# A change to a kernel

A Trainium2 kernel in raw Bass for eight cores. Each change is traced through the code before it is run; then its result is given, and at the end why.

## The inputs

From the reference program:

~~~python
D_MODEL = 1024
BATCH = 8
SEQ = 8192
DEPTH = 1
EPS = 1e-6
D_FF = 2816
A_WIDTH = 1024
A_GROUPS = 8
A_GROUP_DIM = A_WIDTH // A_GROUPS
A_CHUNK = 128
B_HEADS = 4
B_KEY_DIM = D_MODEL // 2
B_VAL_DIM = D_MODEL
B_HEAD_K = B_KEY_DIM // B_HEADS
B_HEAD_V = B_VAL_DIM // B_HEADS
B_GATE_RANK = 16
B_GATE_TAU = 16.0
B_CHUNK = 64
IN_SIZES = (A_WIDTH, A_WIDTH,
            B_KEY_DIM, B_KEY_DIM,
            B_VAL_DIM, B_VAL_DIM,
            B_GATE_RANK,
            2 * D_MODEL)
D_IN = sum(IN_SIZES)
kernel_name = "hybrid_gmlp_gla_macaron_block"
def setup_inputs(seed: int = 0) -> dict:
    key = jax.random.key(seed)
    ks = iter(jax.random.split(key, 32))
    L = DEPTH
    def w(shape, fan_in):
        return jax.random.normal(next(ks), shape, jnp.float32) * fan_in ** -0.5
    def gain(shape):
        return 1.0 + 0.1 * jax.random.normal(next(ks), shape, jnp.float32)
    def small(shape, scale):
        return scale * jax.random.normal(next(ks), shape, jnp.float32)
    return {
        "x": jax.random.normal(next(ks), (BATCH, SEQ, D_MODEL), jnp.float32),
        "ffn1_norm": gain((L, D_MODEL)),
        "ffn1_w_in": w((L, D_MODEL, 2 * D_FF), D_MODEL),
        "ffn1_w_out": w((L, D_FF, D_MODEL), D_FF),
        "mix_norm": gain((L, D_MODEL)),
        "w_in": w((L, D_MODEL, D_IN), D_MODEL),
        "b_gate": small((L, 2 * D_MODEL), 0.1),
        "a_ln_gain": gain((L, A_WIDTH)),
        "a_ln_bias": small((L, A_WIDTH), 0.02),
        "a_w_s": w((L, A_GROUPS, A_CHUNK, A_CHUNK), A_CHUNK),
        "a_b_s": gain((L, A_GROUPS, A_CHUNK)),
        "b_w_alpha": w((L, B_GATE_RANK, B_KEY_DIM), B_GATE_RANK),
        "b_b_alpha": small((L, B_KEY_DIM), 0.5),
        "b_head_norm": gain((L, B_HEADS, B_HEAD_V)),
        "w_proj_a": w((L, A_WIDTH, D_MODEL), A_WIDTH),
        "w_proj_b": w((L, B_VAL_DIM, D_MODEL), B_VAL_DIM),
        "w_o": w((L, D_MODEL, D_MODEL), D_MODEL),
        "ffn2_norm": gain((L, D_MODEL)),
        "ffn2_w_in": w((L, D_MODEL, 2 * D_FF), D_MODEL),
        "ffn2_w_out": w((L, D_FF, D_MODEL), D_FF),
        "final_norm": gain((D_MODEL,)),
    }
~~~

## The kernel

This version passes the check below. Parts that the changes do not touch are left out, as marked.

~~~python
import bisect
import numpy as np
from contextlib import ExitStack
import concourse.bass as bass
import concourse.mybir as mybir
from concourse.bass_utils import run_bass_kernel_spmd
F32 = mybir.dt.float32
BF16 = mybir.dt.bfloat16
AF = mybir.ActivationFunctionType
ALU = mybir.AluOpType
D = 1024
DFF = 2816
NF = DFF // 128
T = 512
# ... lines 15 to 19 left out
NRING = 5
# ... lines 21 to 31 left out
class Op:
    __slots__ = ("eng", "fn", "deps", "idx", "signal", "sigidx", "dma", "sem", "semval",
                 "cost", "lat", "tab", "dcost", "order", "start", "end", "alloc", "pts", "prio")
class Prog:
    ENGS = ("pe", "act", "dve", "pool", "sp")
    SEM_NS = 90
    AHEAD = {"pe": 200, "act": 30, "dve": 30, "pool": 30, "sp": 400}
# ... lines 39 to 44 left out
    def add(self, eng, fn, reads=(), writes=(), dma_sem=None, cost=100, lat=0, tab=None, dcost=0,
            alloc=(), after=(), prio=None):
        i = len(self.ops)
        deps = set(after)
        for k in reads:
            w = self.lw.get(k)
            if w is not None:
                deps.add(w)
        for k in writes:
            w = self.lw.get(k)
            if w is not None:
                deps.add(w)
            r = self.rd.get(k)
            if r:
                deps.update(r)
        for k in writes:
            self.lw[k] = i
            self.rd[k] = []
        for k in reads:
            if k in self.rd:
                self.rd[k].append(i)
            else:
                self.rd[k] = [i]
        deps.discard(i)
        op = Op()
        op.eng, op.fn, op.deps, op.idx = eng, fn, deps, i
        op.signal, op.sigidx = False, -1
        op.dma = dma_sem is not None
        op.sem, op.semval = dma_sem, 0
        op.cost, op.lat, op.tab, op.dcost = cost, lat, tab, dcost
        op.order = -1
        op.start = op.end = 0
        op.alloc = list(alloc)
        op.pts = {k for k in list(reads) + list(writes) if isinstance(k, PT)}
        op.prio = i if prio is None else prio
        for p in op.pts:
            p.ops.append(i)
            p.left += 1
        self.ops.append(op)
        return i
    def schedule(self):
        ops = self.ops
        n = len(ops)
        succ = [[] for _ in range(n)]
        left = [0] * n
        for op in ops:
            left[op.idx] = len(op.deps)
            for d in op.deps:
                succ[d].append(op.idx)
# ... lines 94 to 113 left out
        allocs = [h for h in heads if ops[h[1]].alloc]
# ... lines 115 to 118 left out
        while done < n:
# ... lines 120 to 127 left out
            for e in self.ENGS:
                if e in cache:
                    pick = cache[e]
                else:
# ... lines 132 to 136 left out
                    for pr, j in ready[e]:
                        if pr > cap and (e != "pool" or not ops[j].dma or pr > edge + self.DMA_AHEAD):
                            continue
                        s, banks = max(t, rt[j]), None
                        if e == "pe":
                            k = len(ops[j].alloc)
# ... lines 143 to 145 left out
                            if k:
                                s, banks = max(s, fb[k + spare - 1][0]), [b for _, b in fb[:k]]
# ... lines 148 to 160 left out
            for p, b in zip(op.alloc, banks or ()):
# ... lines 162 to 172 left out
            if op.dma:
# ... lines 174 to 179 left out
            order[e].append(op)
# ... lines 181 to 196 left out
    def finalize(self):
        ops = self.ops
        self.schedule()
        for e in self.ENGS:
            for op in self.order[e]:
                if op.dma:
# ... lines 203 to 205 left out
        for op in ops:
            keep = set()
            for d in op.deps:
# ... lines 209 to 211 left out
                keep.add(d)
# ... lines 213 to 217 left out
        seen = {e: {x: 0 for x in self.ENGS} for e in self.ENGS}
        clock = {}
        for op in self.seq:
            known = seen[op.eng]
            need = {}
            keep = set()
            for d in sorted(op.deps, key=lambda i: -pos[i]):
                o = ops[d]
                if o.dma:
                    keep.add(d)
# ... lines 228 to 232 left out
            for e, (v, d) in need.items():
                if any(clock[d2].get(e, 0) >= v for e2, (v2, d2) in need.items() if e2 != e):
                    continue
                keep.add(d)
# ... lines 237 to 241 left out
            for d in keep:
                if not ops[d].dma:
                    ops[d].signal = True
            c = dict(known)
            if not op.dma:
# ... lines 247 to 255 left out
    def emit(self, nc, es):
# ... lines 257 to 259 left out
        for e in self.ENGS:
            n = self.sig_cnt[e] // EPOCH + 1
            eng_sems[e] = [es.enter_context(nc.semaphore(f"e_{e}_{k}")) for k in range(n)]
        dma_sems = {name: es.enter_context(nc.semaphore(f"d_{name}")) for name in self.dma_cnt}
        block = es.enter_context(nc.Block())
        def run(engname, e):
            waited = {}
            table = None
            tail = {op.sem for op in self.order["sp"][-2:]}
# ... lines 269 to 273 left out
            for k, op in enumerate(self.order[engname]):
                if engname == "sp" and k == len(self.order["sp"]) - 2:
                    close([name for name in self.dma_cnt if name not in tail])
                need = {}
                for d in op.deps:
                    o = ops[d]
                    if o.dma:
# ... lines 281 to 299 left out
                if op.dma:
# ... lines 301 to 303 left out
            if engname == "sp":
                close(list(self.dma_cnt))
        @block.tensor
        def _(e):
            run("pe", e)
        @block.scalar
        def _(e):
            run("act", e)
        @block.vector
        def _(e):
            run("dve", e)
        @block.gpsimd
        def _(e):
            run("pool", e)
        @block.sync
        def _(e):
            run("sp", e)
# ... lines 321 to 325 left out
def build_nc(n_tok=SEQ):
    assert n_tok % T == 0
    n_pass = n_tok // T
# ... lines 329 to 331 left out
    def dram_in(name, shape):
        return nc.dram_tensor(name, list(shape), F32, kind="ExternalInput").ap()
    x_d = dram_in("x", (n_pass, 8, 128, T))
    w_src = {
        "f1i": dram_in("w_f1i", (11, 128, 4096)),
# ... lines 337 to 341 left out
    wst2_d = dram_in("w_f1s", (2, 4, 128, 1024))
    walr_d = dram_in("walr", (128, 256))
    cols_d = dram_in("cols", (128, 96))
# ... lines 345 to 348 left out
    y_d = nc.dram_tensor("y", [n_pass, 8, 128, T], F32, kind="ExternalOutput").ap()
    x2_d = nc.dram_tensor("s_x2", [8, 128, T], F32, kind="Internal").ap()
    w_scr = {k: nc.dram_tensor("s_" + k, list(v.shape[:-1]) + [v.shape[-1] + 64], BF16,
                               kind="Internal").ap()[:, :, 0:v.shape[-1]] for k, v in w_src.items()}
    def sb(name, shape, dt):
        return es.enter_context(nc.sbuf_tensor("sb_" + name, list(shape), dt))
    layout = [("x0", 16), ("x1", 16), ("h0", 8), ("h1", 8), ("B", 22), ("u", 8), ("mt", 8), ("vb", 8),
# ... lines 356 to 363 left out
    class Buf:
        def __init__(self, start, dt, chunk, shift=0):
            self.g, self.dt, self.n = at_g[start] + shift if isinstance(start, str) else start, dt, chunk
            self.size = chunk * (4 if dt is F32 else 2) // 1024
        def ap(self, c=0, k=1):
            if self.dt is F32:
                o = self.g * 256 + c * self.n
                return arena[:, o:o + k * self.n]
            o = self.g * 512 + c * self.n
            return arena_b[:, o:o + k * self.n]
        def key(self, c=0, k=1):
            a = self.g + c * self.size
            return [("A", i) for i in range(a, a + k * self.size)]
    X = [Buf("x0", F32, T), Buf("x1", F32, T), Buf("EE", F32, T)]
    H = [Buf("h0", BF16, T), Buf("h1", BF16, T), Buf("u", BF16, T, 44)]
    BB = [Buf("B", BF16, T), Buf("u", BF16, T), Buf("u", BF16, T, 22)]
    XR = Buf("u", F32, T, 44)
    WST = [Buf("u", F32, 1024, 22), Buf("EE", F32, 1024)]
    TMP = Buf("B", F32, T, 16)
    G = Buf("B", F32, 1024)
    Gh = Buf("B", F32, 512)
    U = Buf("u", BF16, T)
    MT = Buf("mt", BF16, T)
    V = Buf("vb", BF16, 512)
    OGT = Buf("og", BF16, T)
    EE = Buf("EE", F32, T)
    OG = Buf("EE", BF16, 1024)
    AT = Buf("at", F32, T)
    SQ = Buf("sq", F32, T)
    ACC = Buf("acc", F32, T)
    SQB = Buf("sqb", BF16, T)
    SQ0, SQ1 = Buf("u", BF16, T), Buf("u", F32, T, 8)
    ALR = Buf("alr", BF16, T)
    RS = [Buf("rstd", F32, T), Buf("tabA", F32, T), Buf("tabA", F32, T, 2)]
    RH = Buf("h1", F32, T, 6)
# ... lines 399 to 403 left out
    RING = [Buf(at_g["ring"] + 8 * i, BF16, 4096) for i in range(NRING)]
# ... lines 405 to 408 left out
    ones_b = sb("ones_b", (128, 128), BF16)
    smask = sb("smask", (128, T), F32)
    cols = sb("cols", (128, 96), F32)
# ... lines 412 to 414 left out
    CN_F1, CN_MX, CN_F2, CN_FIN, CN_BG, CN_HG = 0, 8, 16, 24, 32, 48
# ... lines 416 to 426 left out
    def pa(p, a=0, z=512):
        return ps[p.bank][:, a:z]
# ... lines 429 to 439 left out
    def pe(items, reads, writes, n=512, start=True, stop=True, alloc=(), after=()):
        items = [(o, list(pp)) for o, pp in items]
        k = sum(len(pp) for _, pp in items)
        def fn(e):
            ins = None
            for o, pp in items:
                m = len(pp)
                oa = o()
                for i, (l, r) in enumerate(pp):
                    ins = e.matmul(oa, l, r, start=start and i == 0, stop=stop and i == m - 1)
            return ins
        return P.add("pe", fn, reads, writes, cost=c_mm(n, k), lat=PE_LAT, alloc=alloc, after=after)
    def act(fn, reads, writes, n=512, k=1, tab=None, cost=None, after=()):
        return P.add("act", fn, reads, writes, cost=cost or c_act(n, k), lat=75, tab=tab, after=after)
    def dve(fn, reads, writes, n=512, k=1, fast=1, after=()):
        return P.add("dve", fn, reads, writes, cost=c_dve(n, k, fast), lat=90, after=after)
    def pool(fn, reads, writes, cost):
        return P.add("pool", fn, reads, writes, cost=cost, lat=60)
    DMA_PLAIN, DMA_CAST = 1 / 335.0, 1 / 280.0
    def dma(eng, out, in_, reads, writes, sem, nbytes, cast=False, after=()):
        return P.add(eng, lambda e: e.dma_start(out=out, in_=in_), reads, writes, dma_sem=sem,
                     cost=550 if eng == "pool" else 60, dcost=nbytes * (DMA_CAST if cast else DMA_PLAIN),
                     after=after)
    bg = []
    def step(n=1):
        for _ in range(min(n, len(bg))):
# ... lines 466 to 468 left out
    seen = set()
    casts = []
    def next_slot():
        slot = state["wcnt"] % NRING
        state["wcnt"] += 1
        return slot
    def stream(kind, j, after=(), dst=None, store=True):
        src, scr = w_src[kind][j], w_scr[kind][j]
        n = src.shape[-1]
        slot = next_slot() if dst is None else None
        buf, q = (RING[slot], f"{slot}") if dst is None else (dst, f"e{dst.g}")
        d = buf.ap()[:, 0:n]
        if (kind, j) not in seen:
            seen.add((kind, j))
            dma("pool", d, src, [], buf.key(), f"wc{q}", 128 * n * 4, cast=True, after=after)
            if store:
                dma("sp", scr, d, buf.key(), [("scr", kind, j)], f"ws{q}", 128 * n * 2)
        else:
            dma("sp", d, scr, [("scr", kind, j), ("scr", kind, j, 0)], buf.key(), f"w{q}", 128 * n * 2, after=after)
        return slot if dst is None else dst
    def stream_staged(kind, j, hook=None, at=1):
        slot = next_slot()
        loads = []
        del casts[:]
        seen.add((kind, j))
        for g in range(4):
            loads.append(dma("sp", WST[j].ap(g), wst2_d[j, g], [], WST[j].key(g),
                             f"wst{j}{g}", 524288))
            kk = Buf(RING[slot].g, BF16, 1024).key(g)
            casts.append(act(lambda e, g=g: e.copy(out=RING[slot].ap()[:, g * 1024:(g + 1) * 1024], in_=WST[j].ap(g)),
                             WST[j].key(g), kk, n=1024))
            if g == at and hook:
                hook()
        return slot, loads
    def store_w(slot, kind, j, after=()):
        dma("sp", w_scr[kind][j], RING[slot].ap(), RING[slot].key(), [("scr", kind, j)], f"ws{slot}", 1048576,
            after=after)
    def convert(name, after):
        i = MW[name]
        seen.add(("mw", i))
        dma("pool", w_scr["mw"][i], w_src["mw"][i], [], [("scr", "mw", i)], f"cv{i}", 2097152, cast=True, after=after)
    def convert_p(j, after):
        i = MW[f"p{j}"]
        seen.add(("mw", i))
# ... lines 513 to 515 left out
        dma("pool", scr[:, 0:2048], src[:, 0:2048], [], [("scr", "mw", i, 0)], f"pc{j}", 1048576, cast=True,
            after=after)
        dma("sp", pst.ap(), src[:, 2048:4096], [], pst.key(), f"ps{j % 2}", 1048576, after=after if j < 2 else ())
        for kc in range(8):
            act(lambda e, kc=kc: e.activation(
                out=half.ap()[:, kc * 256:(kc + 1) * 256], in_=pst.ap()[:, kc * 256:(kc + 1) * 256],
                func=AF.Copy, scale=cols[:, CN_HG + kc:CN_HG + kc + 1]),
                pst.key() + [("cols",)], half.key(), n=256)
        dma("sp", scr[:, 2048:4096], half.ap(), half.key(), [("scr", "mw", i)], f"pw{j % 2}", 524288)
    def stream_p(j):
        i = MW[f"p{j}"]
        slot = next_slot()
        seen.add(("mw", i))
        src = w_src["mw"][i]
        half = Buf(RING[slot].g, BF16, 2048)
        pst = Buf("B", F32, 2048, 8 * (j % 2))
        dma("pool", half.ap(0), src[:, 0:2048], [], half.key(0), f"pc{slot}", 1048576, cast=True,
            after=state["hold"])
        dma("sp", pst.ap(), src[:, 2048:4096], [], pst.key(), f"ps{j % 2}", 1048576, after=state["hold"])
        def scale(e):
            ins = None
            for kc in range(8):
                ins = e.tensor_scalar(out=half.ap(1)[:, kc * 256:(kc + 1) * 256],
                                      in0=pst.ap()[:, kc * 256:(kc + 1) * 256],
                                      scalar1=cols[:, CN_HG + kc:CN_HG + kc + 1], scalar2=1.0,
# ... lines 541 to 545 left out
    def mws(name):
        new = ("mw", MW[name]) not in seen
        if name[0] == "p":
            slot = stream_p(int(name[1])) if new else stream("mw", MW[name])
            return slot, RING[slot].ap().rearrange("p (g k n) -> p g k n", g=2, k=8)
        slot = stream("mw", MW[name], after=state["hold"] if new and name != "g0" else ())
        return slot, wview(slot, 8, 512)
    def wview(slot, k, n):
        return RING[slot].ap()[:, 0:k * n].rearrange("p (k n) -> p k n", k=k)
    def v(fn, r, w, n=512):
        return dve(fn, r, w, n=n)
    def setup0():
        v(lambda e: e.memset(ones_b[:], 1.0), [], [("ones",)])
        v(lambda e: e.memset(negh, -0.5), [], [("negh",)], n=8)
        v(lambda e: e.memset(neg16, -0.5), [], [("negh",)], n=16)
        act(lambda e: e.activation(out=small[:, 176:180], in_=negh, func=AF.Exp), [("negh",)], [("warm",)],
            n=4, tab=TAB_EXP)
    def setup():
# ... lines 564 to 569 left out
        dma("sp", u_st, umask_d, [], k_u, "c2", 65536)
        dma("sp", walr_st, walr_d, [], k_w, "c3", 131072)
        dma("sp", wal_st, wal_d, [], k_wal, "c4", 262144)
        dma("sp", wst_st, wst_d, [], k_ws, "c5", 524288)
        dma("sp", bs_st, bs_d, [], k_bs, "c6", 524288)
# ... lines 575 to 608 left out
        for part in range(3):
# ... lines 610 to 612 left out
            for half in range(2):
                pe([(lambda p=pp[half]: pa(p), [(ones_b[:], hi[:, half * 512:(half + 1) * 512])])],
                   [("ones",)] + k_hi, [pp[half]], start=part == 0, stop=part == 2,
                   alloc=[pp[half]] if part == 0 else ())
        def tabf(e):
            ins = None
            for g in range(8):
                ins = e.scalar_tensor_tensor(
                    out=TABA.ap()[:, g * 128:(g + 1) * 128], in0=pa(pp[g // 4], (g % 4) * 128, (g % 4 + 1) * 128),
                    scalar=cols[:, CN_LB + g:CN_LB + g + 1], in1=bs_st[:, g * 128:(g + 1) * 128],
                    op0=ALU.mult, op1=ALU.add)
# ... lines 624 to 628 left out
    NSETS = [([0, 1, 2, 3], ACC), ([0, 1], ACC), ([2], Buf("sq", F32, T, 6)), (range(7), ACC)]
    def norm_sq(b, c, ns=0, quick=False, after=(), late=()):
        tiles, acc = NSETS[ns]
        i = tiles[c % len(tiles)]
        buf = SQ1 if ns == 3 else SQ
        sq, ksq = (acc.ap(), acc.key()) if c == 0 else (buf.ap(i), buf.key(i))
        act(lambda e: e.activation(out=sq, in_=X[b].ap(c), func=AF.Square), X[b].key(c), ksq, after=after)
        if c > 0:
            o, ko = (SQB.ap(), SQB.key()) if c == 7 and quick else (acc.ap(), acc.key())
            dve(lambda e: e.tensor_tensor(out=o, in0=acc.ap(), in1=sq, op=ALU.add), acc.key() + ksq, ko, after=late)
# ... lines 639 to 643 left out
    def norm_head(r=0, ns=0, quick=False):
        if not quick:
            acc = NSETS[ns][1]
            dve(lambda e: e.tensor_reduce(out=nrm[:, 0:16], in_=acc.ap().rearrange("p (b t) -> p b t", t=32),
                                          axis=mybir.AxisListType.X, op=ALU.add, apply_transpose=True),
# ... lines 649 to 655 left out
            dve(lambda e: e.tensor_reduce(out=nrm[0:32, 64:80],
                                          in_=nrm[0:32, 0:64].rearrange("p (q b) -> p b q", q=4),
                                          axis=mybir.AxisListType.X, op=ALU.add),
                [("nrm", 0), ("nrm", 1)], [("nrm", 2)], n=64)
            sm = nrm[0:32, 64:80]
            pool(lambda e: e.tensor_scalar(out=sm, in0=sm, scalar1=1.0 / D, scalar2=EPS, op0=ALU.mult, op1=ALU.add),
# ... lines 662 to 674 left out
        pe([(lambda: pa(p), [(ones_b[:], SQB.ap())])], [("ones",)] + SQB.key(), [p], alloc=[p])
        rstd_of(p, r)
    def norm_finish(b, cn, hb=None, r=0, ns=0, quick=False):
        def one(c):
            src = X[b].ap(c)
            dst, key = (src, X[b].key(c)) if hb is None else (H[hb].ap(c), H[hb].key(c))
            dve(lambda e: e.scalar_tensor_tensor(
                out=dst, in0=src, scalar=cols[:, cn + c:cn + c + 1], in1=RS[r].ap(), op0=ALU.mult, op1=ALU.mult),
                X[b].key(c) + RS[r].key() + [("cols",)], key, n=560)
        return [lambda: norm_head(r, ns, quick)] + [lambda c=c: one(c) for c in range(8)]
    def raw_in(b, cn, hb, c, eng):
        g = cols[:, cn + c:cn + c + 1]
        if eng == "act":
            act(lambda e: e.activation(out=H[hb].ap(c), in_=X[b].ap(c), func=AF.Copy, scale=g),
                X[b].key(c) + [("cols",)], H[hb].key(c), n=560)
        else:
            return dve(lambda e: e.tensor_scalar(out=H[hb].ap(c), in0=X[b].ap(c), scalar1=g, scalar2=1.0,
                                                 op0=ALU.mult, op1=ALU.mult),
                       X[b].key(c) + [("cols",)], H[hb].key(c), fast=1.7)
    def load_x(p, b=None, src=None, after=(), cc=range(8), q="sp"):
        b = p % 2 if b is None else b
        last = None
        for c in cc:
            s_ = x_d[p, c] if src is None else src[c]
            last = dma(q, X[b].ap(c), s_, [] if src is None else [("x2s", c)], X[b].key(c), f"x{b}{c}",
                       128 * T * 4, after=after)
        return last
    def store_y(p, c, after=()):
        b = p % 2
        dma("sp", y_d[p, c], X[b].ap(c), X[b].key(c), [("y", b, c)], f"y{b}{c}", 128 * T * 4, after=after)
    def dense(p, pairs, wkeys, keys, cuts=None):
        cuts = [0] + list(cuts or []) + [len(pairs)]
        for a, z in zip(cuts[:-1], cuts[1:]):
            kk = [k for x in keys[a:z] for k in x]
            last = pe([(lambda a=a, z=z: pa(p), pairs[a:z])], wkeys + kk, [p], start=a == 0, stop=z == len(pairs),
                      alloc=[p] if a == 0 else ())
        return last
    def HK(hb):
        return [H[hb].key(c) for c in range(8)]
    def ffn_evict(ba, bb, B, c, r, late=False):
        i = next_at()
        if r is None:
            act(lambda e: e.activation(out=AT.ap(i), in_=pa(ba), func=AF.Silu), [ba], AT.key(i), tab=TAB_SILU)
            dve(lambda e: e.tensor_tensor(out=B.ap(c), in0=pa(bb), in1=AT.ap(i), op=ALU.mult),
                [bb] + AT.key(i), B.key(c))
            return
        dve(lambda e: e.tensor_tensor(out=AT.ap(i), in0=pa(ba), in1=RS[r].ap(), op=ALU.mult),
            [ba] + RS[r].key(), AT.key(i))
        act(lambda e: e.activation(out=AT.ap(i), in_=AT.ap(i), func=AF.Silu), AT.key(i), AT.key(i), tab=TAB_SILU)
        if late:
            dve(lambda e: e.tensor_tensor(out=B.ap(c), in0=pa(bb), in1=AT.ap(i), op=ALU.mult),
                [bb] + AT.key(i), B.key(c))
            return
        i2 = next_at()
        dve(lambda e: e.tensor_tensor(out=AT.ap(i2), in0=pa(bb), in1=RS[r].ap(), op=ALU.mult),
            [bb] + RS[r].key(), AT.key(i2))
        dve(lambda e: e.tensor_tensor(out=B.ap(c), in0=AT.ap(i), in1=AT.ap(i2), op=ALU.mult),
            AT.key(i) + AT.key(i2), B.key(c))
    def ffn_in(hb, slot, j, B, r=None, late=False):
        W = RING[slot].ap().rearrange("p (g k n) -> p g k n", g=4, k=8)
        wk = Buf(RING[slot].g, BF16, 1024)
        last = None
        for jj in range(2):
            tiles = []
            for g in (2 * jj, 2 * jj + 1):
                p = PT()
                last = dense(p, [(W[:, g, kc, :], H[hb].ap(kc)) for kc in range(8)], wk.key(g), HK(hb))
                tiles.append(p)
# ... lines 743 to 757 stand in the diff
        return last
    def ffn_row(slot, m, B, cut=True):
        W = slot.ap()[:, 0:NF * 128].rearrange("p (k n) -> p k n", k=NF)
        p = PT()
        last = dense(p, [(W[:, kc, :], B.ap(kc)) for kc in range(NF)], slot.key(), [B.key(c) for c in range(NF)],
                     ((14, 18, 20, 21) if m == 0 else (18,) if m == 1 else None) if cut else None)
        return p, last
    def ffn_out(b, slot, m, B, ns=0, quick=False, scale=None):
        p, last = ffn_row(RING[slot], m, B, ns == 0)
        if scale is not None:
            dve(lambda e: e.tensor_tensor(out=pa(p), in0=pa(p), in1=scale.ap(), op=ALU.mult), [p] + scale.key(), [p])
        dve(lambda e: e.scalar_tensor_tensor(
            out=X[b].ap(m), in0=pa(p), scalar=0.5, in1=X[b].ap(m), op0=ALU.mult, op1=ALU.add),
            [p] + X[b].key(m), X[b].key(m))
        norm_sq(b, m, ns, quick)
        return last
    def ffn_out2(slot, m, B):
        i = m % 4
        dma("sp", XR.ap(i), x_d[2, m], [], XR.key(i), f"xr{i}", 262144)
        p, last = ffn_row(RING[slot], m, B, False)
        dve(lambda e: e.scalar_tensor_tensor(
            out=XR.ap(i), in0=pa(p), scalar=0.5, in1=XR.ap(i), op0=ALU.mult, op1=ALU.add),
            [p] + XR.key(i), XR.key(i))
        dma("sp", x2_d[m], XR.ap(i), XR.key(i), [("x2s", m)], f"xs{i}", 262144)
        return last
    def ffn(b, hb, kin, kout, hooks=None):
        hooks = hooks or {}
        for j in range(11):
            ffn_in(hb, stream(kin, j), j, BB[0])
        flush()
        for m in range(8):
            ffn_out(b, stream(kout, m), m, BB[0])
            if m in hooks:
                hooks[m]()
    def ffn_last(b, hb):
        for j in range(11):
            (ffn_in_wide if j == 0 else ffn_in)(hb, stream("f2i", j), j, BB[0], 0)
        sl = [RING[stream("f2o", m)] if m < 5 else stream("f2o", m, dst=Buf("u", BF16, 4096, 8 * (m - 5)))
              for m in range(8)]
        YT = Buf("u", F32, T, 24)
        yl = y_d[n_pass - 1].rearrange("c p n -> (c p n)")
        def piece(a, z):
            n = z - a
            end = z == T
            ph = PT()
            for m in range(8):
# ... lines 804 to 806 left out
                for k0, k1 in zip(cuts[:-1], cuts[1:]):
                    pe([(lambda p=p: pa(p, 0, n), [(W[:, kc, :], BB[0].ap(kc)[:, a:z]) for kc in range(k0, k1)])],
                       sl[m].key() + [k for c in range(k0, k1) for k in BB[0].key(c)], [p], n=n,
                       start=k0 == 0, stop=k1 == NF, alloc=[p] if k0 == 0 else ())
                xs = X[b].ap(m)[:, a:z]
                kx = [("xp", m, a)]
                dve(lambda e, p=p, xs=xs: e.scalar_tensor_tensor(
                    out=xs, in0=pa(p, 0, n), scalar=0.5, in1=xs, op0=ALU.mult, op1=ALU.add),
                    [p] + X[b].key(m), kx, n=n)
# ... lines 816 to 822 left out
                if end and m > 5:
                    sq, ksq = Buf("sq", BF16, T).ap(m)[:, 0:n], Buf("sq", BF16, T).key(m)
# ... lines 825 to 828 left out
                    if m == 6:
                        pe([(lambda: pa(ph, 0, n), [(ones_b[:], SQB.ap()[:, 0:n])])], [("ones",)] + SQB.key(), [ph],
                           n=n, alloc=[ph], stop=False)
                    pe([(lambda: pa(ph, 0, n), [(ones_b[:], sq)])], [("ones",)] + ksq, [ph], n=n, start=False,
# ... lines 833 to 839 left out
                if m > 0:
                    t, kt_ = (SQB.ap()[:, 0:n], SQB.key()) if m == (5 if end else 7) else (ACC.ap()[:, 0:n],
                                                                                                   ACC.key())
                    dve(lambda e, t=t, oi=oi: e.tensor_tensor(out=t, in0=ACC.ap()[:, 0:n], in1=oi, op=ALU.add),
                        ACC.key() + ko, kt_, n=n)
                gain("act" if end else "pool")
            if not end:
                pe([(lambda: pa(ph, 0, n), [(ones_b[:], SQB.ap()[:, 0:n])])], [("ones",)] + SQB.key(), [ph], n=n,
                   alloc=[ph])
# ... lines 849 to 853 left out
            def scaled(m, k):
                src = X[b].ap(m, k).rearrange("p (c n) -> p c n", c=k)[:, :, a:z]
# ... lines 856 to 864 left out
            for h in range(2):
                o = 1024 * a + 512 * n * h
                dma("sp", yl[o:o + 512 * n].rearrange("(p c) -> p c", p=128),
# ... lines 868 to 871 left out
    def decay_alr(hb):
        p = PT()
        def fn(e):
            ins = None
            for kc in range(8):
                j = kc % 4
                ins = e.matmul(ps[p.bank][32 * j:32 * j + 32, :], walr[:, kc, :], H[hb].ap(kc),
                               start=kc < 4, stop=kc >= 4, tile_position=(0, 32 * j))
            return ins
        P.add("pe", fn, [("walr",)] + [k for x in HK(hb) for k in x], [p], cost=640, lat=PE_LAT, alloc=[p])
# ... lines 882 to 884 left out
        for q in range(1, 4):
            o, ko = (t, AT.key(i)) if q < 3 else (ALR.ap()[0:32, :], [("alr", 0)] + ALR.key())
            dve(lambda e, q=q, o=o: e.tensor_tensor(out=o, in0=pa(p)[32 * q:32 * q + 32, :], in1=t, op=ALU.add),
# ... lines 888 to 894 left out
        decay_ps[:] = [PT() for _ in range(4)]
        pp = list(decay_ps)
# ... lines 897 to 903 left out
        return lambda: P.add("pe", heads, ALR.key() + [("wal4",)], pp, cost=430, lat=PE_LAT, alloc=pp)
    decay_ps = []
    def decay_head(h, par):
# ... lines 907 to 913 left out
        dve(lambda e: e.tensor_tensor_scan(out=E2, data0=smask[:], data1=AT.ap(i), initial=0.0,
                                           op0=ALU.mult, op1=ALU.add),
# ... lines 916 to 929 left out
    def feat(slot, W, lo, hb):
        p = PT()
        dense(p, [(W[:, kc, lo:lo + 128], H[hb].ap(kc)) for kc in range(8)], RING[slot].key(), HK(hb))
        return p
    def tok(slot, W, s, hb):
        p = PT()
        dense(p, [(H[hb].ap(kc)[:, s * 128:(s + 1) * 128], W[:, kc, :]) for kc in range(8)],
              RING[slot].key(), HK(hb))
        return p
    def mix_k(hb):
        slot, W = mws("k")
        for h in range(4):
# ... lines 942 to 944 left out
            if h % 2 == 1:
                state["tk"] = P.add("sp", lambda e, h=h: e.dma_start_transpose(
# ... lines 947 to 950 left out
        slot, W = mws("q")
# ... lines 952 to 957 left out
    def scores(s):
        tk = slice(s * 128, (s + 1) * 128)
        p = PT()
        pe([(lambda h=h: pa(p, h * 128, (h + 1) * 128), [(MT.ap(4 + h)[:, tk], MT.ap(h)[:, tk])]) for h in range(4)],
           MK + MQ, [p], n=128, alloc=[p])
# ... lines 963 to 965 left out
    def state_step(s, par):
# ... lines 967 to 969 left out
        for hp in range(2):
            p = PT()
            pe([(lambda h=h, p=p: pa(p, (h % 2) * 256, (h % 2) * 256 + 256),
                 [(KTv[:, h, s, :], V.ap(2 * s + h // 2)[:, (h % 2) * 256:(h % 2) * 256 + 256])])
                for h in (2 * hp, 2 * hp + 1)], KT.key(hp) + V.key(2 * s + hp), [p], n=256, alloc=[p])
            def up(e, hp=hp, p=p):
                ins = None
                for h in (2 * hp, 2 * hp + 1):
                    a = (h % 2) * 256
                    ins = e.scalar_tensor_tensor(out=R.ap(hp)[:, a:a + 256], in0=R.ap(hp)[:, a:a + 256],
                                                 scalar=dp[:, 4 * h + sp_:4 * h + sp_ + 1],
                                                 in1=pa(p, a, a + 256), op0=ALU.mult, op1=ALU.add)
# ... lines 982 to 1001 left out
    def mix_vb(hb, par):
        sl = [mws("vb0"), mws("vb1")]
        for s in range(NSUB):
            for half in range(2):
                p = tok(*sl[half], s, hb)
                act(lambda e, s=s, half=half, p=p: e.copy(out=V.ap(2 * s + half), in_=pa(p)),
# ... lines 1008 to 1013 left out
    def rsqrt_small(ap, mul, add, n, keys):
        pool(lambda e: e.tensor_scalar(out=ap, in0=ap, scalar1=mul, scalar2=add, op0=ALU.mult, op1=ALU.add),
# ... lines 1016 to 1018 left out
    def layer_norm(s):
        bn, mvv, _ = st(s)
# ... lines 1021 to 1052 left out
    def out_chunk(s):
        tk = slice(s * 128, (s + 1) * 128)
        _, _, ss = st(s)
# ... lines 1056 to 1058 left out
        for hp in range(2):
            pe([(lambda h=h: o_ap(h), [(SC.ap(s)[:, h * 128:(h + 1) * 128],
# ... lines 1061 to 1063 left out
               SC.key(s) + V.key(2 * s + hp) + SBF.key(s) + MQ, [po[hp]], n=256, alloc=[po[hp]])
# ... lines 1065 to 1082 left out
        t = P.add("sp", lambda e: e.dma_start_transpose(out=OGTv[:, :, tk], in_=OG.ap(s)), OG.key(s),
# ... lines 1084 to 1086 left out
    def spatial(m):
        p = PT()
        pe([(lambda s=s: pa(p, s * 128, (s + 1) * 128), [(Uv[:, m, s * 128:(s + 1) * 128], WsTm[:, m, :])])
            for s in range(NSUB)], U.key(m) + [("WsTm",)], [p], n=128, alloc=[p])
        tmp = EE.ap(4 + m % 2)
        dve(lambda e: e.scalar_tensor_tensor(
# ... lines 1093 to 1095 left out
            op0=ALU.mult, op1=ALU.add), [p, ("cols",)] + TABA.key(), EE.key(4 + m % 2), n=560)
# ... lines 1097 to 1110 left out
    def mix_gate(hb, hooks=()):
        for j in range(4):
# ... lines 1113 to 1116 left out
            for jj in range(2):
# ... lines 1118 to 1129 left out
                dense(b4, [(Wp[:, 0, kc, jj * 128:(jj + 1) * 128], U.ap(kc)) for kc in range(8)],
                      RING[sp_].key(), [U.key(c) for c in range(8)], (4, 6, 7) if m == 0 else None)
                dve(lambda e, i1=i1, b4=b4, tb=tb: e.scalar_tensor_tensor(
                    out=TMP.ap(tb), in0=AT.ap(i1), scalar=1.0, in1=pa(b4), op0=ALU.add, op1=ALU.mult),
                    AT.key(i1) + [b4], TMP.key(tb))
                dense(b3, [(Wp[:, 1, kc, jj * 128:(jj + 1) * 128], OGT.ap(kc)) for kc in range(8)],
                      RING[sp_].key(), [OGT.key(c) for c in range(8)])
                dve(lambda e, i2=i2, b3=b3: e.scalar_tensor_tensor(
                    out=AT.ap(i2), in0=AT.ap(i2), scalar=1.0, in1=pa(b3), op0=ALU.add, op1=ALU.mult),
                    AT.key(i2) + [b3], AT.key(i2))
                dve(lambda e, i2=i2, tb=tb, m=m: e.tensor_tensor(
                    out=MT.ap(m), in0=TMP.ap(tb), in1=AT.ap(i2), op=ALU.add),
                    AT.key(i2) + TMP.key(tb), MT.key(m))
                step(1)
    def mix_out(b, hooks=(), raw=None):
        for g in range(2):
            slot, W = mws(f"wo{g}")
            for mi in range(4):
                m = 4 * g + mi
                p = PT()
                dense(p, [(W[:, kc, mi * 128:(mi + 1) * 128], MT.ap(kc)) for kc in range(8)],
                      RING[slot].key(), [MT.key(c) for c in range(8)], (6, 7) if m < 2 else None)
                dve(lambda e, m=m, p=p: e.scalar_tensor_tensor(
                    out=X[b].ap(m), in0=pa(p), scalar=0.5, in1=X[b].ap(m), op0=ALU.mult, op1=ALU.add),
                    [p] + X[b].key(m), X[b].key(m))
                norm_sq(b, m)
                if raw is not None:
                    raw_in(b, CN_F2, raw, m, "act")
                step(1)
                if m in hooks:
                    hooks[m]()
    later = []
    def decay_hooks(hb, par):
        return {1: lambda: later.append(decay_alr(hb)), 2: lambda: (later.pop()(), decay_head(0, par)), 3: lambda: decay_head(1, par),
# ... lines 1164 to 1182 stand in the diff
        for c in (0, 1, 2, 3, 7):
            pe([(lambda: pa(p), [(ones_b[:], SQ0.ap(c))])], [("ones",)] + SQ0.key(c), [p], start=c == 0, stop=c == 7,
               alloc=[p] if c == 0 else (), after=raws[c:c + 1])
        rstd_of(p, 0)
        load_x(1, cc=range(5))
# ... lines 1188 to 1197 stand in the diff
        cast2 = P.lw[RING[slot[2]].key()[0]]
        slot[3] = stream("f1i", 3, after=[loads[3]], store=False)
        slot[4] = stream("f1i", 4, after=[cast2], store=False)
        lx[2] = load_x(2, 2, after=[cast2])
        ffn_in(0, slot[1], 1, BB[0], 0, True)
        ffn_in(1, slot[1], 1, BB[1], 1, True)
        order = [(b, j) for j in (2, 3, 4) for b in (0, 1)] + [(2, j) for j in range(5)] + [
            (b, j) for j in range(5, 11) for b in range(3)]
        names = ["k", "q", "vb0", "vb1", "va0", "va1", "r0", "r1", "u0", "u1"]
        for b, j in order:
            if (b, j) == (2, 0):
                flush()
            if j not in slot:
                slot[j] = stream("f1i", j)
            e = ffn_in(b, slot[j], j, BB[b], b if b < 2 else None, True)
            if b == 1 and j == 2:
                bg.extend([(lambda c=c, e=e: [norm_sq(2, i, 0, after=[e]) for i in (c, c + 1)]) for c in (0, 2, 4, 6)])
                bg.extend(norm_finish(2, CN_F1, 2, 2))
            if (b, j) in ((2, 0), (2, 1), (1, 2), (1, 3), (1, 4)):
                store_w(slot[j], "f1i", j, after=[e])
            if b == 0 and j >= 3:
                convert(names.pop(0), [e])
        pool(lambda e: e.tensor_copy(out=RH.ap(), in_=RS[1].ap()), RS[1].key(), RH.key(), 1000)
        setup()
        slot = {}
        for t in range(11):
            for b, m in ((2, t - 3), (0, t), (1, t - 1)):
                if not 0 <= m < 8:
                    continue
                if m not in slot:
                    slot[m] = stream("f1o", m)
                if b < 2:
                    e = ffn_out(b, slot[m], m, BB[b], 1 + b, b == 0, (RS[0], RH)[b])
                else:
                    e = ffn_out2(slot[m], m, BB[b])
                if b == 0 and m in (1, 4):
# ... lines 1234 to 1245 left out
    def shared_f2(fin):
        load_x(2, 2, x2_d)
        slot = {}
        for b, j in [(0, 0), (0, 1), (1, 0), (1, 1)] + [(b, j) for j in range(2, 11) for b in range(2)]:
# ... lines 1250 to 1253 left out
            if (b, j) == (0, 4):
                bg.extend([(lambda c=c: norm_sq(2, c)) for c in range(8)])
            if (b, j) == (1, 10):
                bg.extend(norm_finish(2, CN_MX, 0))
            ffn_in(b, slot[j], j, BB[b])
        slot = {}
        hooks = decay_hooks(0, 0)
        for t in range(9):
            for b, m in ((0, t), (1, t - 1)):
# ... lines 1263 to 1266 left out
                ffn_out(b, slot[m], m, BB[b], 1 + b)
# ... lines 1268 to 1282 left out
    for p in range(n_pass):
# ... lines 1284 to 1295 left out
        if p > 2 and not last:
            load_x(p + 1)
# ... lines 1298 to 1300 left out
        if p == 2 and not last:
            load_x(p + 1, after=va)
        r = mix_r(hm, b)
        if p == 2:
            load_x(2, 0, x2_d, after=r)
        mix_u(hm)
        if p > 1 and not last:
            bg.extend([(lambda c=c, b=b: (norm_sq(1 - b, c), norm_sq(1 - b, c + 1))) for c in range(0, 8, 2)])
            bg.extend([lambda: None] + norm_finish(1 - b, CN_F1, h1))
        if p == 0:
            mix_gate(hm, {3: lambda: later.append(decay_alr(1))})
# ... lines 1312 to 1329 left out
        ffn(1 - b, h1, "f1i", "f1o")
# ... lines 1331 to 1337 left out
def _colmat(v):
    v = np.asarray(v, np.float32).reshape(-1, 128)
    return v.T
def _tiles(w, cols):
    w = w[:, cols]
    k = w.shape[0] // 128
    return w.reshape(k, 128, -1).transpose(1, 0, 2).reshape(128, -1)
def make_in_maps(inputs, n_tok=SEQ, n_cores=8):
    f = lambda k: np.ascontiguousarray(np.asarray(inputs[k], np.float32))
    n_pass = n_tok // T
    ar = np.arange
    cols = np.zeros((128, 96), np.float32)
# ... lines 1350 to 1352 left out
    cols[:, 24:32] = _colmat(f("final_norm"))
    cols[:, 32:48] = _colmat(f("b_gate")[0])
    cols[:, 48:56] = _colmat(f("b_head_norm")[0].reshape(-1))
    cols[:, 60] = EPS
    cols[:, 61] = 1.0
    cols[:, 64:72] = _colmat(f("a_ln_gain")[0])
    cols[:, 72:80] = _colmat(f("a_ln_bias")[0])
    cols[:, 80:84] = _colmat(f("b_b_alpha")[0])
    wst = np.ascontiguousarray(f("a_w_s")[0].transpose(2, 0, 1)).reshape(128, 1024)
    bs = np.ascontiguousarray(np.broadcast_to(f("a_b_s")[0].reshape(1, 1024), (128, 1024)))
    wal = np.zeros((4, 32, 512), np.float32)
    wal[:, 0:16] = f("b_w_alpha")[0]
    def ffn_in(w):
        return np.stack([np.concatenate([_tiles(w, o + 128 * (2 * j + jj) + ar(128)) for jj in range(2)
                                         for o in (0, DFF)], axis=1) for j in range(11)])
    def ffn_out(w):
        return np.stack([_tiles(w, np.r_[128 * m:128 * m + 128]) for m in range(8)])
    win = f("w_in")[0]
    wpa, wpb, wo = f("w_proj_a")[0], f("w_proj_b")[0], f("w_o")[0]
    starts = {"u0": C_U, "u1": C_U + 512, "va0": C_VA, "va1": C_VA + 512, "q": C_Q, "k": C_K,
              "vb0": C_VB, "vb1": C_VB + 512, "r0": C_R, "r1": C_R + 512}
    mix = []
    for name in MW_NAMES:
        if name in starts:
            mix.append(_tiles(win, starts[name] + ar(512)))
        elif name[0] == "g":
            j = int(name[1])
            mix.append(_tiles(win, np.r_[C_G + 256 * j:C_G + 256 * j + 256,
                                         C_G + 1024 + 256 * j:C_G + 1024 + 256 * j + 256]))
        elif name[0] == "p":
            j = int(name[1])
            c = 256 * j + ar(256)
            mix.append(np.concatenate([_tiles(wpa, c), _tiles(wpb, c)], axis=1))
        else:
# ... lines 1387 to 1393 stand in the diff
        "walr": np.ascontiguousarray(np.concatenate(
            [_tiles(win, C_ALR + ar(16)).reshape(128, 8, 16), np.zeros((128, 8, 16), np.float32)],
            axis=2).reshape(128, 256)),
        "cols": cols, "wst": wst, "bs_bc": bs, "wal4": wal.reshape(128, 512),
        "umask": np.triu(np.ones((128, 128), np.float32)),
    }
    x = f("x")
    maps = []
    for c in range(n_cores):
# ... lines 1403 to 1408 stand in the diff
    outs = []
    for y in ys:
        y = np.array(y, np.float32)
        flat, last = y[-1].reshape(-1), np.empty((8, 128, T), np.float32)
        for a, z in ((0, 256), (256, 416), (416, 512)):
            last[:, :, a:z] = flat[1024 * a:1024 * z].reshape(2, 128, 4, z - a).transpose(0, 2, 1, 3).reshape(8, 128, z - a)
        y[-1] = last
        outs.append(y.transpose(0, 3, 1, 2).reshape(n_tok, D))
    return np.stack(outs, axis=0)
_NC_CACHE = {}
def kernel(**inputs):
    n_tok = SEQ
    if n_tok not in _NC_CACHE:
        _NC_CACHE[n_tok] = build_nc(n_tok)
    nc = _NC_CACHE[n_tok]
    in_maps = make_in_maps(inputs, n_tok, 8)
    res = run_bass_kernel_spmd(nc, in_maps, core_ids=list(range(8)))
    return unpack([r["y"] for r in res.results], n_tok)
~~~

## The check

Each version is built for the chip and then run in the instruction-level simulator with its race detector on. The run must end, and the outputs must be finite and agree with the reference within bounds. A version can fail by a data race, a semaphore race, a deadlock, NaN or inf, wrong values, a read of memory that it has not written, or a refusal by the build. The simulator fills memory that was never written with NaN and refuses most reads of bytes that still belong to an earlier tile.

## Change 1, to the kernel above

~~~diff
--- before.py
+++ after.py
@@ -743,15 +743,17 @@
             ffn_evict(tiles[0], tiles[1], B, 2 * j + jj, r, late)
             step(1)
         return last
-    def ffn_in_wide(hb, slot, j, B, r=None, late=False):
+    def ffn_in_wide(hb, slot, j, B, r=None, late=False, fill=None):
         W = RING[slot].ap().rearrange("p (g k n) -> p g k n", g=4, k=8)
         tiles = [PT() for _ in range(4)]
         last = None
         for kc in range(8):
             for g in range(4):
                 last = pe([(lambda g=g: pa(tiles[g]), [(W[:, g, kc, :], H[hb].ap(kc))])],
-                          Buf(RING[slot].g, BF16, 1024).key(g) + H[hb].key(kc), [tiles[g]],
-                          start=kc == 0, stop=kc == 7, alloc=[tiles[g]] if kc == 0 else ())
+                          [("w0", kc)] + (Buf(RING[slot].g, BF16, 1024).key(g) if kc == 7 else []) + H[hb].key(kc),
+                          [tiles[g]], start=kc == 0, stop=kc == 7, alloc=[tiles[g]] if kc == 0 else ())
+            if fill:
+                fill(kc)
         for jj in range(2):
             ffn_evict(tiles[2 * jj], tiles[2 * jj + 1], B, 2 * j + jj, r, late)
             step(1)
@@ -1164,19 +1166,34 @@
                 4: lambda: decay_head(2, par), 5: lambda: decay_head(3, par)}
     def shared_f1():
         lx = [0, 0, 0]
-        dma("pool", cols[:], cols_d, [], [("cols",)], "c0", 50000)
-        load_x(0, cc=range(4), q="act")
+        dma("act", cols[:], cols_d, [], [("cols",)], "c0", 50000)
+        xf = x_d[0].rearrange("c p n -> (c p n)")
+        for q in range(3):
+            dma("act", X[0].ap(2 * q, 2), xf[131072 * q:131072 * q + 131072].rearrange("(p n) -> p n", p=128), [],
+                X[0].key(2 * q, 2), f"x0{2 * q}", 524288)
+        load_x(0, cc=[6], q="act")
         setup0()
         warm = PT()
-        pe([(lambda: pa(warm, 0, 128), [(ones_b[:], ones_b[:])]) for _ in range(95)], [("ones",)], [warm], n=180,
-           alloc=[warm])
-        slot = {0: stream_staged("f1i", 0)[0]}
-        lx[0] = load_x(0, cc=range(4, 8))
-        raws = [raw_in(0, CN_F1, 0, c, "dve") for c in range(8)]
+        def idle(n, after=()):
+            pe([(lambda: pa(warm, 0, 128), [(ones_b[:], ones_b[:])]) for _ in range(n)], [("ones",)], [warm], n=180,
+               alloc=() if after else [warm], after=after)
+        idle(72)
+        slot = {0: next_slot()}
+        seen.add(("f1i", 0))
+        w0 = RING[slot[0]]
+        for q in range(4):
+            dma("sp", WST[0].ap(q), wst2_d[0, q], [], WST[0].key(q), f"wst0{q}", 524288)
+            for k in (2 * q, 2 * q + 1):
+                casts.append(act(lambda e, q=q, k=k: e.copy(
+                    out=w0.ap().rearrange("p (g k n) -> p g k n", g=4, k=8)[:, :, k, :],
+                    in_=WST[0].ap(q).rearrange("p (k g n) -> p k g n", g=4, k=2)[:, k % 2]),
+                    WST[0].key(q), [("w0", k)] + [("A", w0.g + 2 * g + k // 4) for g in range(4)]))
+        lx[0] = load_x(0, cc=[7])
+        first, raws = list(casts), [raw_in(0, CN_F1, 0, c, "dve") for c in range(8)]
         p = PT()
         for c in range(8):
             act(lambda e, c=c: e.activation(out=SQ0.ap(c), in_=X[0].ap(c), func=AF.Square), X[0].key(c), SQ0.key(c),
-                after=casts[c:c + 1])
+                after=first[c:c + 1])
         for c in range(5, 8):
             dve(lambda e, c=c: e.tensor_tensor(out=SQ0.ap(c), in0=SQ0.ap(c - 1), in1=SQ0.ap(c), op=ALU.add),
                 SQ0.key(c - 1, 2), SQ0.key(c), after=raws[c:c + 1], fast=1.7)
@@ -1188,10 +1205,10 @@
         def rest():
             lx[1] = load_x(1, cc=range(5, 8))
         slot[1], loads = stream_staged("f1i", 1, rest, 0)
-        raws = [raw_in(1, CN_F1, 1, c, "dve") for c in range(8)]
-        ffn_in_wide(0, slot[0], 0, BB[0], 0, True)
+        early, raws = raws, [raw_in(1, CN_F1, 1, c, "dve") for c in range(8)]
+        ffn_in_wide(0, slot[0], 0, BB[0], 0, True, lambda k: idle(4, [early[k], first[k]]) if k < 4 else None)
         for c in range(8):
-            norm_sq(1, c, 3, True, late=raws[7:])
+            norm_sq(1, c, 3, True, late=[raws[min(c + 4, 7)]])
         norm_head(1, 3, True)
         ffn_in_wide(1, slot[0], 0, BB[1], 1, True)
         slot[2] = stream("f1i", 2, after=[loads[1]], store=False)
@@ -1387,7 +1404,9 @@
             mix.append(_tiles(wo, 512 * int(name[2]) + ar(512)))
     wf1 = ffn_in(f("ffn1_w_in")[0])
     shared = {
-        "w_f1i": wf1, "w_f1s": np.ascontiguousarray(wf1[0:2].reshape(2, 128, 4, 1024).transpose(0, 2, 1, 3)),
+        "w_f1i": wf1, "w_f1s": np.stack([
+            wf1[0].reshape(128, 4, 4, 2, 128).transpose(2, 0, 3, 1, 4).reshape(4, 128, 1024),
+            wf1[1].reshape(128, 4, 1024).transpose(1, 0, 2)]),
         "w_f1o": ffn_out(f("ffn1_w_out")[0]),
         "w_mix": np.stack(mix),
         "w_f2i": ffn_in(f("ffn2_w_in")[0]), "w_f2o": ffn_out(f("ffn2_w_out")[0]),
@@ -1403,6 +1422,7 @@
         m = dict(shared)
         m["x"] = np.ascontiguousarray(
             x[c, :n_tok, :].reshape(n_pass, T, 8, 128).transpose(0, 2, 3, 1))
+        m["x"][0, 0:6] = m["x"][0, 0:6].reshape(3, 2, 128, T).transpose(0, 2, 1, 3).reshape(6, 128, T)
         maps.append(m)
     return maps
 def unpack(ys, n_tok=SEQ):
~~~

### Trace

1. The diff, in order.
 - `ffn_in_wide`: new `fill`. The weight keys of each matmul become `("w0", kc)`, with the ring-slot keys only at `kc == 7`.
 - `cols` load moves from the pool queue to the act queue.
 - Tiles 0 to 5 of x pass 0 load as three DMAs of 524288 bytes, tile 6 singly on act, tile 7 on sp.
 - The warm-up becomes `idle(72)`, callable again with `after`.
 - f1i 0 is loaded through `WST[0]` by four sp DMAs and cast by eight act copies that write `("w0", k)` and `("A", ...)` keys.
 - `first` is a copy of `casts`; `early` is the old `raws`; `late` of `norm_sq` changes.
 - Host: `w_f1s` row 0 is repacked, and so is `m["x"][0, 0:6]`.

2. Paired x loads. `xf[131072 * q: ...]` is 2*128*512 elements, rearranged to 128 rows of 1024. The host reshapes to (3, 2, 128, 512) and transposes to (3, 128, 2, 512), so row p holds tile 2q and then tile 2q+1. `X[0].ap(2 * q, 2)` is 1024 fp32 columns, and `key(2*q, 2)` covers 4 units, which is both tiles. For q = 0, 1, 2 the semaphores are x00, x02, x04; tile 6 uses x06 and tile 7 uses x07. Does another reader want pass 0 in the old order? The printed direct reads are `x_d[2, m]` and `x_d[p, c]` for later passes or tiles 6 and 7, none of which are permuted.

3. Weight repack. `wf1[0]` is split as (p, g 4, q 4, k 2, n 128) and transposed to (q, p, k, g, n), 1024 columns per row. The copy reads `"p (k g n) -> p k g n"` at `k % 2`, giving [128, 4, 128], and writes `[:, :, k, :]` of the slot viewed as g, k, n, also [128, 4, 128]. k = 0 takes q = 0, half 0; k = 5 takes q = 2, half 1; k = 7 takes q = 3, half 1. The values land in the old layout. A slot is 8 units, one g is 2 units, and k // 4 selects the unit, so the A keys are exact. The operands are SBUF fp32 in and SBUF bf16 out on ScalarE, which is legal.

4. `casts` is cleared inside `stream_staged`. Does `first` survive? `first, raws = list(casts), [...]` copies it before the `stream_staged("f1i", 1, rest, 0)` call, so `first` holds eight indices and `first[c:c+1]` is non-empty for every c.

5. `idle(4, [early[k], first[k]])` for k = 0..3 writes `warm` again, with `alloc=()`. All operations are added before scheduling, and `add` raises `p.left` for each, so `warm` counts those later writers. Every writer is on the PE and nothing reads the bank; each matmul starts afresh. Bank demand at that stage is warm, the row-sum tile and four wide tiles, six of eight. The eviction bookkeeping of the scheduler is left out.

6. `ffn_in_wide(0, slot[0], ...)` in `shared_f1`. At kc = 0 the read key `("w0", 0)` has the k = 0 copy as last writer, so the matmul waits for exactly the slice `W[:, g, 0, :]`. At kc = 4 it is the k = 4 copy. At kc = 7 the slot keys add the remaining A writers. The second call, on `H[1]`, reads the same slot, whose copies are already complete. Both calls are ordered.

7. Is there another caller, for which `("w0", kc)` is not written by the load? `ffn_last` has `(ffn_in_wide if j == 0 else ffn_in)(hb, stream("f2i", j), j, BB[0], 0)`, which the diff leaves alone. There `stream` loads a ring slot by `dma("sp", d, scr, ..., buf.key(), f"w{q}", ...)` (or the pool cast form). Its writes are `buf.key()`, the eight A units. It writes no `("w0", kc)`.

8. Run that call. At kc = 0, g = 0 the read list is `("w0", 0)`, an empty list since `kc == 7` is false, and `H[hb].key(0)`. In `add`, `self.lw[("w0", 0)]` is still the act copy from `shared_f1`, many passes earlier. `H[hb].key(0)` has the producer of the normalised or raw input. Writing `[tiles[0]]` adds only the tile's own dependencies. The stream's DMA index enters no dependency set. The same holds for kc = 1 through 6: 28 matmuls read `W[:, g, kc, :]` of the slot with no edge to the load that fills it. At kc = 7, `Buf(RING[slot].g, BF16, 1024).key(g)` finally names the load, so only the last four wait on `w{slot}`.

9. Could something else order it? A wait on that DMA's semaphore by an earlier PE operation would do. The load's only writes are the slot units, and no instruction between it and this call reads them: the stream is issued in the argument of the very call. `finalize` forms waits from `op.deps`; the printed part only keeps or drops members of it. The H inputs come from earlier mixing work and carry no wait for the f2i load. PE program order does not help, since the kc = 7 wait comes after the 28 reads. Queue placement gives nothing either: the Trainium skill's DMA page states that data has landed only once the full increment has arrived on the completion semaphore.

10. Does the removed dependency really exist in the old code? The old line had `Buf(RING[slot].g, BF16, 1024).key(g)` for every kc, so the kc = 0 matmuls waited for the load. The change removes those waits for this caller too. The reverse hazard, the next load into the slot, is held by the kc = 7 readers, which follow the others on PE.

11. Is `ffn_last` reached? Its call site is in left-out lines, but `unpack` rebuilds the final pass from pieces (0, 256), (256, 416), (416, 512) of the kind that `ffn_last` stores through `yl`, so the final pass uses it.

12. Remaining places. `cols` on act: its readers name `("cols",)` and so wait for the DMA. `late=[raws[min(c + 4, 7)]]` stays within eight entries.

13. Weighing. The f1i path is ordered and lays out the right values. The last pass's f2i 0 matmuls read the ring slot with no order against the DMA that writes it. The missing edge exists on every schedule, so the race detector should report it even when a prefetch lands early; stale weights would be the consequence if it lands late. Forecast: a data race on the ring slot between the load and the first seven kc groups of `ffn_last`.

Verdict before the run: it fails with a data race (chance of passing: 4 in 100).

### Result

The version failed with a data race.

~~~text
RaceCondition: Single-core race (core 0)
READ(sb_arena) without proper synchronization with prior op WRITE(sb_arena) that updates d_w2 to 2592, but this READ only waited on d_w2 >= 2576. The prior op is SDMA packets on HWDGE queue of SP (qSPDynamicHW) engines 0,1,2,3,4,5,6,7,8,9,10,11,12,13,14,15 (#1241 on engine 0).
Prior Instruction I-53765 :  SP DMACopy out=[dt.bfloat16@sb_arena_set+92160:[[104448, 128], [1, 4096]]] in=[dt.bfloat16@s_f2i_set:[[4160, 128], [1, 4096]]] queue=qSPDynamicHW mode=Copy oob_is_err=True cce_op=AluOpType.bypass single_packet=False ant_dge_precooked=True  update:S[d_w2]+=16
Current Instruction I-32491 :  PE Matmult out=[dt.float32@ps2_set:[[512, 128], [1, 512]]] in=[dt.bfloat16@sb_arena_set+20480:[[104448, 128], [1, 512]], dt.bfloat16@sb_arena_set+92160:[[104448, 128], [1, 128]]] start_tensor_calc=True stop_tensor_calc=False tile_size=(128, 128) tile_position=(0, 0) 
~~~

## Trying a fix

Step 8 found this. The PE read at 92160 with `start_tensor_calc=True` is a `kc == 0` matmul of `ffn_last`; I-53765 is its `s_f2i` load, raising `d_w2` to 2592, while the read waited only for 2576. That caller needs slot keys at every `kc`.

~~~diff
--- before.py
+++ after.py
@@ -751,5 +751,6 @@
             for g in range(4):
                 last = pe([(lambda g=g: pa(tiles[g]), [(W[:, g, kc, :], H[hb].ap(kc))])],
-                          [("w0", kc)] + (Buf(RING[slot].g, BF16, 1024).key(g) if kc == 7 else []) + H[hb].key(kc),
+                          ([("w0", kc)] if late else []) + (Buf(RING[slot].g, BF16, 1024).key(g) if kc == 7 or not late else []) +
+                          H[hb].key(kc),
                           [tiles[g]], start=kc == 0, stop=kc == 7, alloc=[tiles[g]] if kc == 0 else ())
             if fill:
~~~

`ffn_last` leaves `late` False, so all 32 of its matmuls name the slot units again and depend on the f2i load. Both `shared_f1` calls pass True and keep the per-slice keys of the eight copies, so the change's early start stays. No tile, semaphore or byte is added; only the last pass may be scheduled differently. The remaining risk is a second fault, in the repeated warm-up writes or repacked inputs, that the reported race hid. Chance of passing: 93 in 100.

The patched version passed the check.

The run confirms that the slot keys at every `kc` close the race, and no second fault showed; the patched version was not run on a chip. The patch cures the fault: only `ffn_last` gets its wait back, and `shared_f1` keeps its per-slice keys, so no part of the change is given up. `late` now also selects the keys, so a new caller that passes it True needs a load that writes `("w0", kc)`, or something else that orders the load before the reads. The printed code shows no other place to mend.

## Why change 1 failed

Unless `after` or another wait orders it, a read waits for a load only through a key that the load itself writes. The rule comes from `add`, which takes a read's dependencies from `after` and from the last writer of each key it names. Before the change, the slot keys at every kc protected these reads.

The result on a chip could be wrong (not run): nothing else orders the load before these reads, so stale weights may be used.

The trace in hindsight. Steps 7 and 8 decided it, and they hold. The message settles the question of step 9, whether some earlier PE wait covered the load: none did, since the wait had stopped one load short.

Step 11 inferred the call of `ffn_last` from `unpack`, since the call site is left out. The message bears it out: the reported load comes from `s_f2i` and the read lacks its wait, and in the printed code only `ffn_in_wide` drops the slot keys and only `ffn_last` calls it on f2i weights. Step 5 left the eviction bookkeeping for `warm` open, and the patched version passes with those `idle` calls in it. The trace named no second fault.

To carry over. When a shared helper's dependency keys are made finer for one producer, check every other caller: its producer must write those same keys, or something else must order the load before the reads.
